# A change to a kernel

A Trainium2 kernel in raw Bass. Each change is traced through the code before it is run; then its result is given, and at the end why.

## The inputs

From the reference program:

~~~python
D_MODEL = 1024
BATCH = 1
SEQ = 256
DEPTH = 2
GRID_W = 64
CTX_LEN = 256
HEAD_DIM = 64
ATTN_WIDTH = D_MODEL // 2
N_Q_HEADS = ATTN_WIDTH // HEAD_DIM
N_KV_HEADS = N_Q_HEADS // 4
GQA_GROUP = N_Q_HEADS // N_KV_HEADS
KV_WIDTH = N_KV_HEADS * HEAD_DIM
POOL_WINDOWS = (2, 4, 8, 16)
N_POOL_GROUPS = len(POOL_WINDOWS)
POOL_WIDTH = D_MODEL // 4
POOL_GROUP = POOL_WIDTH // N_POOL_GROUPS
N_FOURIER_GROUPS = 4
FOURIER_WIDTH = D_MODEL // 4
FOURIER_GROUP = FOURIER_WIDTH // N_FOURIER_GROUPS
MIX_WIDTH = ATTN_WIDTH + POOL_WIDTH + FOURIER_WIDTH
Q_END = ATTN_WIDTH
K_END = Q_END + KV_WIDTH
KV_END = K_END + KV_WIDTH
POOL_END = KV_END + POOL_WIDTH
IN_WIDTH = POOL_END + FOURIER_WIDTH
D_FF = -(-8 * D_MODEL // (3 * 256)) * 256
Q_BLOCK = 128
ROPE_THETA = 10000.0
EPS = 1e-6
CONV_WIDTH = 512
CONV_K = 31
N_HEADS = 8
QK_DIM = 64
V_DIM = 2 * QK_DIM
ATTN_WIDTH_2 = N_HEADS * V_DIM
QK_COLS = N_HEADS * 2 * QK_DIM
D_FF_2 = 4 * D_MODEL
ROPE_BASE = 10000.0
CONV_OFF = 0
def setup_inputs(seed=0):
    out = dict(first_inputs(seed))
    for name, value in second_inputs(seed + 1).items():
        if name != "x":
            out[name + "_2"] = value
    return out
def setup_inputs(seed=0):
    import zlib
    import numpy as np
    out = dict(_drawn_inputs(seed))
    spreads = {}
    factors = {'b_ada': 2.813,
     'g_mix': 5.12,
     'g_ffn': 3.017,
     'q_gain': 8.0,
     'k_gain': 8.0,
     'pool_scale': 7.207,
     'norm1_g_2': 8.0,
     'b_gate_2': 64.0,
     'q_norm_g_2': 28.929,
     'k_norm_g_2': 25.067,
     'lam_q_2': 3.752,
     'lam_k_2': 3.771,
     'attn_norm_g_2': 64.0,
     'b_dw_2': 64.0,
     'conv_ln_g_2': 64.0,
     'conv_ln_b_2': 64.0,
     'norm2_g_2': 6.733}
    for name, (base, spread) in spreads.items():
        noise = np.random.default_rng([zlib.crc32(name.encode()), seed]).standard_normal(out[name].shape)
        drawn = base * np.exp(spread * noise) if base else spread * noise
        out[name] = __import__('jax').numpy.asarray(drawn.astype(out[name].dtype))
    for name, factor in factors.items():
        out[name] = (out[name] * factor).astype(out[name].dtype)
    return out
~~~

## The kernel

This version passes the check below. Parts that the changes do not touch are left out, as marked.

~~~python
from contextlib import ExitStack
import numpy as np
import concourse.bass as bass
from concourse import mybir
P = 128
F32 = mybir.dt.float32
F32R = mybir.dt.float32r
ALU = mybir.AluOpType
ACT = mybir.ActivationFunctionType
AX_X = mybir.AxisListType.X
D = 1024
KD = D // P
NX = 256
NT = 512
HD = 64
FF1 = 2816
FF2 = 4096
CONV_K = 31
PAD = CONV_K // 2
EPS = 1e-6
GRID_W = 64
WINDOWS = (2, 4, 8, 16)
PPAD = 8
RAW = 5
HL = 4
AHEAD = 3
# ... lines 27 to 33 stand in the diff
    def __init__(self, kind=None, i=None, number=None, layer=None, src=None, k0=None, nk=None, n=None, role=None, m=None,
                 gain=None, func=None, dst=None, dst_free=None, other=None, free=None, gate=None, wk0=None, tile=None,
                 k=None, ready=None, mat=None, q=None, slot=None, slot_free=None, norm_done=None, block=None, item=None,
                 bank=None, half=None, which=None, stream=None, what=None, idx=None, h=None, j=None, glu=None, ev=None,
                 first=None, qslot=None, kslot=None, vslot=None, c0=None, keys=None, steps=None, units=None,
                 blocks=None, place=None, total=None, psum=None, sq=None, r=None, made=None,
                 ox=None, todo=None, used=None):
        self.kind, self.i, self.number, self.layer, self.src, self.k0 = kind, i, number, layer, src, k0
        self.nk, self.n, self.role, self.m, self.gain, self.func = nk, n, role, m, gain, func
        self.dst, self.dst_free, self.other, self.free, self.gate, self.wk0 = dst, dst_free, other, free, gate, wk0
        self.tile, self.k, self.ready, self.mat, self.q, self.slot = tile, k, ready, mat, q, slot
        self.slot_free, self.norm_done, self.block, self.item, self.bank, self.half = slot_free, norm_done, block, item, bank, half
        self.which, self.stream, self.what, self.idx, self.h, self.j = which, stream, what, idx, h, j
        self.glu, self.ev, self.first, self.qslot, self.kslot, self.vslot = glu, ev, first, qslot, kslot, vslot
        self.c0, self.keys, self.steps, self.units, self.blocks, self.place = c0, keys, steps, units, blocks, place
        self.todo, self.used = todo, used
        self.quarters, self.folded = {}, False
        self.tail, self.part, self.ahead, self.seam, self.nested, self.square, self.over = False, None, True, None, False, None, "aux"
        self.total, self.psum, self.sq, self.r, self.made, self.ox = total, psum, sq, r, made, ox
VEC = {}
def _columns():
    at = 0
    for layer in range(LAYERS):
        first = layer < 2
        names = [("b_ada", 48), ("g1", 8), ("g2", 8), ("qg", 1), ("kg", 1)]
        names += [("pscale", 2)] if first else [("b_gate", 16), ("og", 1), ("b_dw", 4), ("ln_g", 4), ("ln_b", 4), ("w_dw", 4 * CONV_K)]
        for name, n in names:
            VEC[layer, name] = (at, at + n)
            at += n
    return at
NVEC = _columns()
def hidden_groups(layer):
    n = (FF1 if layer < 2 else FF2) // P
    return [list(range(a, min(a + 8, n))) for a in range(0, n, 8)]
def plan():
    steps, raw, blocks = [], [], []
    third = None
    c = {}
    counts = {}
    last = {}
    used = {}
    def signal(name, n=1):
        c[name] = c.get(name, 0) + n
        return name, c[name]
    def take(resource, slots, release):
        n = used.get(resource, 0)
        used[resource] = n + 1
        slot = n % slots
        before = last.get((resource, slot))
        last[resource, slot] = release
        return slot, before
    def use_aux(s, release=None, over="aux"):
        home = {"aux": ("aux", 0), "sc1": ("sc", 0)}[over]
        s.over = over
        s.aux_value = signal("aux_ready")[1]
        s.aux_free = last.get(home)
        s.rd = last[home] = release or signal("aux_read")
    def step(kind, **kw):
        s = Step(kind=kind, i=counts.get(kind, 0), **kw)
        counts[kind] = s.i + 1
        steps.append(s)
        return s
    def after(name):
        return name, c.get(name, 0)
    def wb(layer, mat, m, src, k0, nk, n, role, part=None, again=None, fold=False, **kw):
        w = again.number if again else len(blocks)
        s = step("wb", number=w, layer=layer, src=src, k0=k0, nk=nk, n=n, role=role, m=m, **kw)
        if again:
            s.src_ready = again.src_ready
        else:
            blocks.append((mat, m, kw.get("wk0", 0), nk))
            s.src_ready = after({"act": "act_ready", "mix": "mix_ready", "conv": "conv_ready"}[src])
        s.part = part
        s.c0 = s.c0 or 0
        s.finished = signal("part_done") if part == 0 else ("wb_done", w + 1)
        s.folded = n == NX and part is None and fold
        release = {"q": "out_act", "v": "out_act", "pool": "out_act", "sg": "out_act", "sig": "out_act"}.get(role, "out_dve")
        if s.folded:
# ... lines 112 to 115 left out
        if third:
            s.out, s.out_free = {"pt": 2, "pv": 3}[third], last.get((third, 0))
# ... lines 118 to 123 left out
    def together(*group, seam=None):
        for a in group:
            a.group = list(group)
            a.seam = seam
    def beside(block, bank="pt"):
# ... lines 129 to 192 left out
    def scores(item):
        item.sc = signal("score_exp")
        _, item.sc_free = take("sc", 1, item.sc)
# ... lines 196 to 206 left out
    def turn_probs(item):
        s = step("T", item=item)
        s.pt = []
        for h in range(2 if item.first else 1):
            ev = signal("pt_read")
            pt, free = take("pt", 2 if item.first or item.layer == 3 else 1, ev)
            pts, pts_free = take("pts", 2, None)
            s.pt.append(Step(bank=pt, free=free, ev=ev, slot=pts, slot_free=pts_free))
        last["e", item.e] = s.pt[-1].ev
        item.pt = s.pt
    def values(item):
        s = step("PV", item=item)
        item.pv_done = signal("pv_done")
        for p in item.pt:
# ... lines 221 to 249 left out
    before = None
# ... lines 251 to 255 left out
        before = None
    def transpose(src, made, v_slot, v_free):
        s = step("tt", src=src, n=made.n, ready=made.rel, slot=v_slot, slot_free=v_free)
        s.ev = signal("pt_read")
        s.pt, s.pt_free = take("pt", 1 if made.layer == 2 else 2, s.ev)
        last[src, 0] = s.ev
        return s
    def ada(layer, bank, half, k, psum="sc"):
        s = step("ada", layer=layer, bank=bank, half=half, k=k, psum=psum)
        s.used = signal("ada_used")
        raw.append(("ada", s))
        home = {"sc": ("sc", 0), "pt": ("pt", 1), "out": ("out", 1)}[psum]
        if (half, k) == (0, 0):
            s.sc_free = last.get(home)
        if (half, k) == (1, KD - 1):
            s.mods = last[home] = signal("mods_read")
            signal("mods_ready")
        return s
# ... lines 274 to 283 left out
    def mod_sums(layer, banks):
        fills, late = [], []
        buffers = {}
        def product(unit, layer, bank, half, k, cond, conds):
            def go():
                s = step("product", layer=layer, bank=bank, half=half, k=k, which=cond)
                if cond == 0:
                    unit.append(s)
                    raw.append(("ada", s))
                s.unit = unit[0]
# ... lines 294 to 296 left out
                if cond == conds - 1:
                    unit[0].used = s.done
# ... lines 299 to 305 left out
        def finish(layer, bank):
            def go():
                s = step("mod", layer=layer, bank=bank, psum="sc", used=last["acc", 1])
# ... lines 309 to 311 left out
        for bank in banks:
            conds = 2 if layer % 2 == 0 or bank == 0 else 1
            for half in range(2):
                for k in range(KD):
                    unit = []
                    for cond in range(conds):
                        fills.append(product(unit, layer, bank, half, k, cond, conds))
                        late = [(n - 1, f) for n, f in late]
                        if late and late[0][0] <= 0:
                            fills.append(late.pop(0)[1])
# ... lines 322 to 324 left out
        for n in range(12):
            late = [(n - 1, f) for n, f in late]
            fills.append(late.pop(0)[1] if late and late[0][0] <= 0 else lambda: None)
# ... lines 328 to 331 left out
    def pump(n):
        for _ in range(min(n, len(waiting))):
            unit = waiting.pop(0)
            ada(*unit, psum="out")
            if unit[2:] == (1, KD - 1):
                break
    def ada_list(layer, banks=range(ADA_BANKS)):
        return [(layer, b, h, k) for b in banks for h in range(2) for k in range(KD)]
# ... lines 340 to 381 left out
    def norm_part(layer, which, c0, n, over, square, act_free, nested=False):
# ... lines 383 to 408 left out
    def tail(make, layer, which, n, grouped=False):
# ... lines 410 to 480 left out
    def ffn(layer, n, fill, seam):
# ... lines 482 to 533 left out
        together(a, b, steps[-1], seam=seam)
# ... lines 535 to 568 left out
    def layer_first(layer, inside, units, r=None, seam=None):
# ... lines 570 to 661 left out
        together(held["k"], held["v"], made["pool", 0], seam=seam)
# ... lines 663 to 692 left out
    def layer_second(layer, seam, ada_head=()):
# ... lines 694 to 699 left out
        def conv_taps(count):
            todo = []
            for _ in range(count):
                left = [t for t in range(len(glu)) if glu[t].role == "glu" and taps_done[t] < CONV_K]
                if not left:
                    break
# ... lines 706 to 799 left out
                held["ot", h] = s
            def low():
                s = step("oxlo", ox=held["ot", h])
                finish_mix(s)
                last["aux", 0] = s.mix
            return [total, scale, turn_back, low]
        conv_gates = []
        def conv_gate_of(m):
            def go():
                s = w("w_gt", m, n, "sig", tile=m)
                s.qg, s.qg_free = take("gate", 4, None)
                if m in (1, 2, 3):
                    s.qg_free = last[("qT", "kT", "v")[m - 1], 0]
                s.qg += 2
                conv_gates.append(s)
            return go
        def conv_product(m):
            def go():
                g = conv_gates[m]
                y = wb(layer, "w_conv_out", m, "conv", 0, 4, n, "yconv", other=g)
                last["gate", g.qg - 2] = y.rel
            return go
        ada_left = list(ada_head)
        q_block, k_block, q_norm, q_done, v_block, k_norm, k_made, k_done, v_turn = head_work(0)
        k_block()
        q_block()
        beside(v_block)
        together(held["k", 0], held["q", 0], held["v", 0], seam=seam)
        conv_gate(0)
        q_norm()
        q_done()
        conv_value(0)
        k_norm()
        k_made()
        v_turn()
        conv_gate(1)
        k_done()
        conv_value(1)
        conv_taps(3)
        for h in range(8):
            its = q_items(False, h % 2, h % 2, h % 2, h, both, (held["kr", h].done, held["qr", h].done, held["vt", h].ev),
                          held["qr", h].norm)
            for it in its:
                it.layer = layer
                it.oslot = h % 2
            def mark(h=h):
                held["o", h - 1] = after("o_ready")
            q_block, k_block, q_norm, q_done, v_block, k_norm, k_made, k_done, v_turn = head_work(h + 1) if h < 7 else [lambda: None] * 9
            total, scale, turn_back, low = out_norm(h - 1) if h else [lambda: None] * 4
            mark = mark if h else lambda: None
            if both:
                groups = [[q_block], [], [mark, q_norm, q_done, k_block], [total], [k_norm, k_made, v_block, k_done],
                          [scale, v_turn], [turn_back, low], []]
            else:
                groups = [[q_block], [k_block, q_norm, q_done], [mark, total, k_norm, k_made, v_block, k_done, scale],
                          [v_turn, turn_back, low]]
            if h < 2:
                if both:
                    groups[2 + 4 * h].append(lambda h=h: conv_gate(2 + h))
                    groups[3 + 4 * h].append(lambda h=h: conv_value(2 + h))
                else:
                    groups[3].append(lambda h=h: conv_pair(2 + h))
            if h == 6:
                groups[-1].append(conv_add)
            if h == 7:
                g, p = conv_gate_of, conv_product
                if both:
                    parts = [[g(0), conv_mean, conv_centre], [conv_squares, g(1), conv_rstd], [conv_scale, g(2)], [g(3)],
                             [p(0), g(4)], [p(1), g(5)], [p(2), g(6)], [p(3), g(7)]]
                else:
                    parts = [[g(0), conv_mean, conv_centre, conv_squares, g(1), conv_rstd], [conv_scale, g(2), g(3)],
                             [p(0), g(4), p(1), g(5)], [p(2), g(6), p(3), g(7)]]
                for a, b in zip(groups, parts):
                    a += b
            if both:
                groups = groups[:4] + [groups[4] + groups[5], groups[6] + groups[7]]
            for j, g in enumerate(groups):
# ... lines 877 to 887 stand in the diff
        attend_last()
        held["o", 7] = after("o_ready")
        total, scale, turn_back, low = out_norm(7)
        total()
        conv_product(4)()
        conv_product(5)()
        scale()
        conv_product(6)()
        conv_product(7)()
        gates = [gate(KD)]
        turn_back()
        low()
        gates.append(gate(KD + 1))
        def merge(y):
            s = step("merge", m=y.m, n=n)
            s.act_free = gates[-1].finished
            s.s_done = y.done
            s.xh = signal("xh_ready")
            signal("act_ready")
        made = []
        for m in range(KD):
            if m > 1:
                gates.append(gate(KD + m))
            if m == KD - 1:
                for y in made[:KD - 2]:
                    merge(y)
            y = product(gates[m], "w_attn_out", m, "mix", KD, "yattn")
            y.by_k = m == 0
            made.append(y)
        for y in made[KD - 2:]:
            merge(y)
        last["cz", 0] = after("act_ready")
        def out(m, n=n, **kw):
            s = wb(layer, "w_out2", m, "act", 0, KD, n, "resid", gate=16, fold=m < KD - 2, **kw)
            s.mods = ("mods_ready", layer * ADA_BANKS + 2)
            return s
        return tail(out, layer, 2, n, grouped=both)
    step("warm", n=12)
    for m in range(KD):
        square = norm_square(m, 0, NT, None)
        square.tail = True
    for w in range(AHEAD):
        step("hi", number=w)
        step("lo", number=w)
    step("lam")
    r = rstd(D, NT, after("square_added"), square=square)
    ada_quarter(0, 0)
    norm_rows(r)
    for k in (1, 2):
        step("warm", n=2)
# ... lines 938 to 946 stand in the diff
    stream, w_at = [], 0
    extra = [e for e in raw if e[0] == "ctx2"]
    def split_upto(n):
        nonlocal w_at
        while w_at < min(n, len(blocks)):
            stream.append(("w", w_at))
            w_at += 1
    for s in steps:
        if s.kind == "hi" and s.number < AHEAD:
            split_upto(s.number + 1)
        elif s.kind == "wb":
            split_upto(s.number + 1 + AHEAD)
            if extra and s.src_ready == ("act_ready", extra[0][1][1]):
                stream.append(extra.pop(0))
        elif s.kind in ("ada", "adq") or s.kind == "product" and s.unit is s:
            s.r = sum(1 for e in stream if e[0] != "ctx2")
            stream.append(("ada", s))
    units = stream
    place = {}
    r = 0
    for e in units:
        if e[0] == "w":
            place[e[1]] = r
        if e[0] != "ctx2":
            r += 1
    return Step(steps=steps, units=units, blocks=blocks, place=place, total=c)
PLAN = plan()
def build(nc, xin, ctx2, vec, cvec, lamv, wsmall, const, stream, out):
    plan_ = PLAN
    steps, blocks, place = plan_.steps, plan_.blocks, plan_.place
    raw_entries = [e for e in plan_.units if e[0] != "ctx2"]
    with ExitStack() as ctx:
        def sb(name, shape, dt=F32):
            return ctx.enter_context(nc.sbuf_tensor(name, shape, dt))
        def bank(name):
            return ctx.enter_context(nc.psum_tensor(name, [P, 512], F32))
        x = sb("x", [P, KD, NT])
        act_both = sb("act", [P, 2, KD, NT], F32R)
        mix_both = sb("mix", [P, 2, KD, NT], F32R)
        act_hi, act_lo = act_both[:, 0, :, :], act_both[:, 1, :, :]
        mix_hi, mix_lo = mix_both[:, 0, :, :], mix_both[:, 1, :, :]
        conv_hi = sb("conv_hi", [P, 4, NT], F32R)
        conv_lo = sb("conv_lo", [P, 4, NT], F32R)
        raw = sb("raw", [P, RAW, UNIT])
        w_hi = sb("w_hi", [P, HL, UNIT], F32R)
        w_lo = sb("w_lo", [P, HL, UNIT], F32R)
        vecs = sb("vecs", [P, NVEC])
        cv = sb("cv", [P, 2, KD, 2])
        lam_in = sb("lam_in", [HD, 2, 4])
        lam_prod = sb("lam_prod", [HD, 4])
        lam_e = sb("lam_e", [P, 4])
        lam_minus = sb("lam_minus", [P, 2])
        small = sb("small", [P, 8, HD])
        consts = sb("consts", [P, const.shape[1]])
        mods = sb("mods", [P, LAYERS, 48, 2])
        eps = sb("eps", [P, 2])
        pick = sb("pick", [P, 3])
        rq = sb("rq", [P, 2, 8])
        q_y = sb("q_y", [P, 8])
        q_ms = sb("q_ms", [P, 8])
        q_sq = sb("q_sq", [P, 8])
        n_y = sb("n_y", [P, 2, 8])
        n_ms = sb("n_ms", [P, 2, 8])
        n_sq = sb("n_sq", [P, 2, 8])
        n_r = sb("n_r", [P, 2, 8])
        stage = sb("stage", [P, 5248])
        q_t = sb("q_t", [P, 2, NT])
        k_t = sb("k_t", [P, 2, NT])
        v_t = sb("v_t", [P, 2, 4, P])
        vf = sb("vf", [P, NT])
        qg = sb("qg", [P, 2, NT])
        sq = sb("sq", [P, NT])
        e_t = sb("e_t", [P, 4, NT])
        p_t = sb("p_t", [P, 2, 4, P])
        o_t = sb("o_t", [P, NT])
        gate_t = sb("gate_t", [P, NT])
        o_ss = sb("o_ss", [P, 2, 4])
        o_ms = sb("o_ms", [P, 2, 4])
        o_y = sb("o_y", [P, 2, 4])
        o_sq = sb("o_sq", [P, 2, 4])
        o_r = sb("o_r", [P, 2, 4])
        turn = sb("turn", [P, NX])
        turned = sb("turned", [P, NX])
        smax = sb("smax", [P, 2, 4])
        ssum = sb("ssum", [P, 2, 4, 2])
        srec = sb("srec", [P, 2, 4])
        outs = [bank("out0"), bank("out1")]
        scores_of = ctx.enter_context(nc.psum_tensor("sc", [P, 2, 512], F32))
        scb = [scores_of[:, 0, :], scores_of[:, 1, :]]
        ptb = [bank("pt0"), bank("pt1")]
        pvb = bank("pv")
        outb = outs + [ptb[0], pvb]
        aux = bank("aux")
        at = [0]
        def part(n):
            at[0] += n
            return consts[:, at[0] - n:at[0]]
        ident, ones, heads = part(P), part(P), part(2)
        rope_c, rope_s = part(NX), part(NX)
        dft = part(2 * 2 * NX).rearrange("p (j n) -> p j n", j=2)
        chan_c, chan_s = part(HD), part(HD)
        inv = part(2 * NX).rearrange("p (i t) -> p i t", i=2)
        row = NX + 2 * PAD
        z_pad = stage[:, 0:8 * row].rearrange("p (t s n) -> p t s n", t=4, s=2)
        z_sum = stage[:, 8 * row:8 * row + 4 * NT].rearrange("p (t n) -> p t n", t=4)
        z_sq = stage[:, 0:4 * NT].rearrange("p (t n) -> p t n", t=4)
        merged = stage[:, 0:KD * NT].rearrange("p (m n) -> p m n", m=KD)
        prow = NX + 2 * PPAD
        p_in = stage[:, 0:4 * prow].rearrange("p (i s n) -> p i s n", i=2, s=2)
        p_out = stage[:, 1088:2112].rearrange("p (i n) -> p i n", i=2)
        f_in = stage[:, 2112:2624]
        f_tok = stage[:, 2624:3136].rearrange("p (t n) -> p t n", t=4)
        f_dft = stage[:, 3136:4160].rearrange("p (c n) -> p c n", c=2)
        p_sum = [stage[:, 4160:4704].rearrange("p (s n) -> p s n", s=2),
                 stage[:, 4704:5248].rearrange("p (s n) -> p s n", s=2)]
        f_chan = o_t
        spare = dft.rearrange("p j n -> p (j n)")
        sq_o = spare[:, 0:NT]
        squares_of = {"sq": sq, "sqo": sq_o, "z": z_sq[:, 0, :]}
        o_rows = [o_t[:, :].rearrange("p (t n) -> p t n", n=P), spare[:, NT:2 * NT].rearrange("p (t n) -> p t n", n=P)]
# ... lines 1067 to 1072 stand in the diff
        def col(layer, name, j=0, n=1):
            a = VEC[layer, name][0] + j
            return vecs[:, a:a + n]
        names = """wb_done part_done out_act out_dve hi_ready lo_ready ada_used mods_read mods_ready square_done square_added
            aux_ready aux_read guess_ready rstd_done xn_ready xc_ready xh_ready act_ready qk_ready windows_done pt_ready pt_read
            scores_done max_ready score_exp p_ready pv_done mix_ready lin_hi hid_hi relu_done half_out tap_done o_ready
            o_mean o_guess ox_ready ox_hi ln_sum ln_sq ln_x ln_h s_done ln_done vec_in cond_in lam_in const_in ctx2_in small_in stored part_mods
            silu_ready sin_ready turn_ready dve_seq act_seq pool_seq bank_zero lam_ready sum_exp q_guess q_norm conv_ready
            product_added mods_summed""".split()
        S = {n: ctx.enter_context(nc.semaphore(n)) for n in names}
        landed = [ctx.enter_context(nc.semaphore(f"landed{j}")) for j in range(RAW)]
        x_in = [ctx.enter_context(nc.semaphore(f"x_in{j}")) for j in range(4)]
        block = ctx.enter_context(nc.Block())
        def wait(eng, what):
            if what is not None and what[1] > 0:
                eng.wait_ge(S[what[0]], what[1])
        def wait_landed(eng, r):
            eng.wait_ge(landed[r % RAW], 16 * (r // RAW + 1))
        def halves(n):
            return range(n // NX)
        last_block = len(blocks)
        @block.sync
        def _(sp):
            sp.dma_start(cv[:, :, :, :], cvec).then_inc(S["cond_in"], 16)
            sp.dma_start(lam_in[:, :, :], lamv).then_inc(S["lam_in"], 16)
            for j in range(4):
                sp.dma_start(x[:, 2 * j:2 * j + 2, :], xin[:, 2 * j:2 * j + 2, :]).then_inc(x_in[j], 16)
                if j == 1:
                    sp.dma_start(consts[:, 0:2 * P + 2], const[:, 0:2 * P + 2]).then_inc(S["const_in"], 16)
            r = 0
            offset = 0
            for kind, what in plan_.units:
                if kind == "ctx2":
                    wait(sp, what)
                    sp.dma_start(x[:, :, NX:NT], ctx2).then_inc(S["ctx2_in"], 16)
                    continue
                if r == AHEAD:
                    sp.dma_start(vecs[:, :], vec).then_inc(S["vec_in"], 16)
                if r == 17 + AHEAD:
                    sp.dma_start(consts[:, 2 * P + 2:], const[:, 2 * P + 2:]).then_inc(S["const_in"], 16)
                    sp.dma_start(small[:, :, :], wsmall).then_inc(S["small_in"], 16)
                if r >= RAW:
                    before = raw_entries[r - RAW]
                    if before[0] == "w":
                        sp.wait_ge(S["lo_ready"], before[1] + 1)
                    else:
                        wait(sp, before[1].used)
                n = UNIT if kind == "ada" else blocks[what][3] * P
                src = stream[offset:offset + P * n].rearrange("(p n) -> p n", p=P)
                sp.dma_start(raw[:, r % RAW, 0:n], src).then_inc(landed[r % RAW], 16)
                offset += P * n
                r += 1
            for s in steps[-KD:]:
                wait(sp, s.rel)
                sp.dma_start(out[s.m * P:(s.m + 1) * P, :], x[:, s.m, 0:NX]).then_inc(S["stored"], 16)
            sp.wait_ge(S["stored"], 16 * KD)
        @block.tensor
        def _(pe):
            seen = {"act": 0, "mix": 0, "conv": 0}
            def need(src, name, value):
                if value > seen[src]:
                    seen[src] = value
                    pe.wait_ge(S[name], value)
            def sum_squares(s):
                wait(pe, s.ready)
                wait(pe, s.aux_free)
                if s.square:
                    wait(pe, s.square.sq_done)
                sums = heads if s.mat == "heads" else ones[:, 0:2]
                to = banks[s.over]
                for t in range(s.n // P):
                    cols = slice(s.c0 + t * P, s.c0 + (t + 1) * P)
                    ins = nc.tensor.matmul(to[:, 2 * t:2 * t + 2], squares_of[s.sq][:, cols], sums, start=True, stop=not s.square)
                    if s.square:
                        ins = nc.tensor.matmul(to[:, 2 * t:2 * t + 2], qg[:, s.square.qg, cols], sums, start=False, stop=True)
                ins.then_inc(S["aux_ready"], 1)
            def spread_rows(s):
                wait(pe, s.r.done)
# ... lines 1151 to 1172 left out
            for s in steps:
                if s.kind == "warm":
                    pe.wait_ge(S["bank_zero"], 3)
                    for _ in range(s.n):
                        nc.tensor.matmul(ptb[0][:, 0:NX], stage[:, 0:P], stage[:, 0:NX], start=True, stop=True)
# ... lines 1178 to 1183 left out
                elif s.kind == "ada":
# ... lines 1185 to 1187 left out
                    ada_bank = ada_banks[s.psum]
# ... lines 1189 to 1203 left out
                elif s.kind == "wb" and s is s.group[0]:
# ... lines 1205 to 1209 left out
                    parts = s.seam.parts if s.seam else []
                    for p, part in enumerate(parts):
                        for k in range(s.nk):
                            if p == 0 and k in s.seam.inside:
                                step = s.seam.inside[k]
# ... lines 1215 to 1235 left out
                    for k in range(0 if parts else s.nk):
                        for unit in s.quarters.get(k, ()):
                            ada_quarter(unit)
# ... lines 1239 to 1270 left out
                elif s.kind == "busy":
                    pe.wait_ge(S["const_in"], 32)
                    for _ in range(s.n):
# ... lines 1274 to 1281 left out
                elif s.kind == "tt":
# ... lines 1283 to 1285 left out
                    for t in range(s.n // P):
                        ins = nc.tensor.transpose(ptb[s.pt][:, t * P:(t + 1) * P], src[:, t * P:(t + 1) * P], ident)
# ... lines 1288 to 1315 left out
                elif s.kind == "S":
# ... lines 1317 to 1322 left out
                    for t in range(it.tiles):
                        queries = slice(it.c0 + t * P, it.c0 + (t + 1) * P)
                        for h in range(2):
                            rows = slice(HD * h, HD * h + HD)
                            ins = nc.tensor.matmul(scb[h][:, t * n:(t + 1) * n], q_t[rows, it.qslot, queries],
                                                   k_t[rows, it.kslot, a:b], start=True, stop=True)
                    ins.then_inc(S["scores_done"], 1)
                elif s.kind == "T":
                    it = s.item
                    wait(pe, it.p_ready)
                    for h, t in enumerate(s.pt):
# ... lines 1334 to 1337 left out
                elif s.kind == "PV":
# ... lines 1339 to 1343 left out
                    for h, t in enumerate(it.pt):
# ... lines 1345 to 1366 left out
        def _(act):
# ... lines 1368 to 1386 left out
            def hidden_hi():
                if held:
                    s = held.pop()
# ... lines 1390 to 1395 left out
            for s in steps:
# ... lines 1397 to 1520 left out
                elif s.kind == "tt":
# ... lines 1522 to 1525 left out
                    nc.scalar.copy(dst[:, 0:nt, :], ptb[s.pt][:, 0:s.n].rearrange("p (t n) -> p t n", n=P)).then_inc(S["pt_read"], 1)
# ... lines 1527 to 1544 left out
                elif s.kind == "T":
                    for t in s.pt:
# ... lines 1547 to 1593 left out
        def _(pool):
# ... lines 1595 to 1625 left out
        def _(dve):
            chain = [0]
            held = []
            def link(ins):
                chain[0] += 1
                ins.then_inc(S["dve_seq"], 1)
                dve.wait_ge(S["dve_seq"], chain[0])
            def split_lo(number):
                if number >= last_block:
                    return
                dve.wait_ge(S["hi_ready"], number + 1)
                n = blocks[number][3] * P
                nc.vector.tensor_tensor(w_lo[:, number % HL, 0:n], raw[:, place[number] % RAW, 0:n],
                                        w_hi[:, number % HL, 0:n].bitcast(F32), ALU.subtract).then_inc(S["lo_ready"], 1)
            due = []
            def split_due(s=None):
                if due:
                    split_lo(due.pop())
                if s is None:
                    return
                if s.layer in (1, 3) and s.role in ("q", "v", "pool", "glu", "sig", "yconv", "yattn"):
                    due.append(s.number + AHEAD)
                else:
                    split_lo(s.number + AHEAD)
            def hidden_lo():
                if held:
                    s = held.pop()
                    dve.wait_ge(S["hid_hi"], s.hi[1])
                    nc.vector.tensor_tensor(mix_lo[:, s.j, 0:s.n], e_t[:, 2 + s.hf, 0:s.n],
                                            mix_hi[:, s.j, 0:s.n].bitcast(F32), ALU.subtract).then_inc(S["mix_ready"], 1)
            for b in range(2):
                nc.vector.memset(scb[b][:, :], 0.0)
            nc.vector.memset(outb[1][:, :], 0.0).then_inc(S["bank_zero"], 1)
            nc.vector.memset(eps[:, 0:1], EPS)
            nc.vector.memset(pick[:, 0:3:2], 0.0)
            nc.vector.memset(pick[:, 1:2], 1.0)
            nc.vector.memset(eps[:, 1:2], HD * EPS).then_inc(S["bank_zero"], 1)
            nc.vector.memset(stage[:, 0:4 * prow], 0.0).then_inc(S["bank_zero"], 1)
            dve.wait_ge(S["lam_in"], 16)
            nc.vector.tensor_tensor(lam_prod[:, :], lam_in[:, 0, :], lam_in[:, 1, :], ALU.mult).then_inc(S["lam_ready"], 1)
            for s in steps:
                if s.kind == "lam":
                    dve.wait_ge(S["vec_in"], 16)
                    for j in range(2):
                        og = col(2 + j, "og")
                        nc.vector.tensor_scalar(og, og, 1.0 - LAM_INIT[j], None, ALU.mult)
                    dve.wait_ge(S["lam_ready"], 3)
                    for j in range(2):
                        minus = lam_minus[:, j:j + 1]
                        link(nc.vector.tensor_tensor(minus, lam_e[:, 2 * j + 1:2 * j + 2], lam_e[:, 2 * j:2 * j + 1], ALU.subtract))
                        link(nc.vector.tensor_scalar(minus, minus, -LAM_INIT[j], None, ALU.add))
                elif s.kind == "adq" and s.k == 3:
                    dve.wait_ge(S["ada_used"], s.used[1])
                    tr = k_t[:, 1, s.q * P:(s.q + 1) * P]
                    nc.vector.transpose(tr, scb[s.half][:, 0:P]).then_inc(S["mods_read"], 1)
                    dve.wait_ge(S["mods_read"], s.mods[1])
                    made = tr.rearrange("p (m j) -> p m j", j=32)
                    m = 2 * s.q
                    wide = lambda name, at: col(0, name, at, 2).rearrange("p (m o) -> p m o", o=1).to_broadcast([P, 2, 2])
                    scale = mods[:, 0, 8 + m:10 + m, :]
                    link(nc.vector.tensor_tensor(scale, made[:, 2:4, 0:2], wide("b_ada", 8 + m), ALU.add))
                    nc.vector.tensor_tensor(mods[:, 0, m:m + 2, :], made[:, 0:2, 0:2], wide("b_ada", m), ALU.add)
                    nc.vector.scalar_tensor_tensor(out=scale, in0=scale, scalar=1.0, in1=wide("g1", m), op0=ALU.add, op1=ALU.mult)\
                        .then_inc(S["part_mods"], 1)
                    if s.q == 3:
                        dve.wait_ge(S["part_mods"], 4)
                        nc.vector.tensor_copy(mods[:, 0, 0:1, 0:1], mods[:, 0, 0:1, 0:1]).then_inc(S["mods_ready"], 1)
                elif s.kind == "product":
                    acc = mod_acc[:, s.half, s.which, :]
                    unit = raw[:, s.unit.r % RAW, :]
                    cond = cv[:, s.layer // 2, s.k, s.which:s.which + 1]
                    dve.wait_ge(S["silu_ready"], 1)
                    wait_landed(dve, s.unit.r)
                    if s.k == 0:
                        wait(dve, s.free)
                        nc.vector.tensor_scalar(acc, unit, cond, None, ALU.mult).then_inc(S["product_added"], 1)
                    else:
                        wait(dve, s.before)
                        nc.vector.scalar_tensor_tensor(out=acc, in0=unit, scalar=cond, in1=acc, op0=ALU.mult, op1=ALU.add)\
                            .then_inc(S["product_added"], 1)
                elif s.kind == "ada":
# ... lines 1707 to 1713 stand in the diff
                    md = mods[:, s.layer, b0:b0 + 16, :]
                    bias = col(s.layer, "b_ada", b0, 16).rearrange("p (m o) -> p m o", o=1).to_broadcast([P, 16, 2])
                    link(nc.vector.tensor_tensor(md, tr.rearrange("p (m j) -> p m j", j=32)[:, :, 0:2], bias, ALU.add))
                    if s.bank == 1:
                        nc.vector.tensor_copy(md[:, 0:1, 0:1], md[:, 0:1, 0:1]).then_inc(S["mods_ready"], 1)
                    else:
                        m0 = 8 if s.bank == 0 else 32
                        g = col(s.layer, "g1" if s.bank == 0 else "g2", 0, 8).rearrange("p (m o) -> p m o", o=1).to_broadcast([P, 8, 2])
                        sc = mods[:, s.layer, m0:m0 + 8, :]
                        nc.vector.scalar_tensor_tensor(out=sc, in0=sc, scalar=1.0, in1=g, op0=ALU.add, op1=ALU.mult)\
                            .then_inc(S["mods_ready"], 1)
                elif s.kind == "wb":
                    ps = outb[s.out][:, 0:s.n]
                    if s.role not in ("hid", "sqr"):
                        hidden_lo()
                        split_due(None if s.role == "resid" else s)
                    if s.folded and s.role != "resid":
                        wait(dve, s.half)
                        t = e_t[:, s.qg if s.role == "sg" else 2 + s.hf, 0:s.n]
                        ins = nc.vector.tensor_tensor(t, ps, t, ALU.add)
                        if s.role == "sg":
                            ins.then_inc(S["out_dve"], 1)
                            continue
                        link(ins)
                        if s.role == "hid":
                            wait(dve, s.other.made)
                            nc.vector.tensor_tensor(t, t, e_t[:, s.other.qg, 0:s.n], ALU.mult).then_inc(S["out_dve"], 1)
                        else:
                            nc.vector.scalar_tensor_tensor(out=t, in0=t, scalar=0.0, in1=t, op0=ALU.max, op1=ALU.mult)\
                                .then_inc(S["out_dve"], 1)
                        hidden_lo()
                        split_due(s)
                        held.append(s)
                    elif s.role == "hid":
                        dve.wait_ge(S["out_act"], s.other.rel[1])
                        wait(dve, s.hf_free)
                        dve.wait_ge(S["wb_done"], s.number + 1)
                        nc.vector.tensor_tensor(e_t[:, 2 + s.hf, 0:s.n], e_t[:, s.other.qg, 0:s.n], ps, ALU.mult).then_inc(S["out_dve"], 1)
                        hidden_lo()
                        split_due(s)
                        held.append(s)
                    elif s.role == "sqr":
                        dve.wait_ge(S["relu_done"], s.relu[1])
                        wait(dve, s.hf_free)
                        nc.vector.tensor_tensor(e_t[:, 2 + s.hf, 0:s.n], e_t[:, s.sg, 0:s.n], ps, ALU.mult).then_inc(S["out_dve"], 1)
                        hidden_lo()
                        split_due(s)
                        held.append(s)
                    elif s.role == "glu":
                        if s.m == 0:
                            for c0 in (0, PAD + NX):
                                link(nc.vector.memset(z_pad[:, :, :, c0:c0 + PAD], 0.0))
                        dve.wait_ge(S["out_act"], s.other.rel[1])
                        dve.wait_ge(S["wb_done"], s.number + 1)
                        nc.vector.tensor_tensor(z_pad[:, s.m, 0:s.n // NX, PAD:PAD + NX],
                                                e_t[:, s.other.qg, 0:s.n].rearrange("p (s n) -> p s n", n=NX),
                                                ps.rearrange("p (s n) -> p s n", n=NX), ALU.mult).then_inc(S["out_dve"], 1)
                    elif s.role == "resid":
                        wait(dve, s.mods)
                        wait(dve, s.finished)
                        wide = min(s.n, NX)
                        for at in range(0, s.n, wide):
                            cols, h = slice(s.c0 + at, s.c0 + at + wide), (s.c0 + at) // NX
                            ins = nc.vector.scalar_tensor_tensor(
                                out=x[:, s.m, cols], in0=ps[:, at:at + wide], scalar=mods[:, s.layer, s.gate + s.m, h:h + 1],
                                in1=x[:, s.m, cols], op0=ALU.mult, op1=ALU.add)
                        if s.folded:
                            link(ins)
                            ins = nc.vector.scalar_tensor_tensor(
                                out=x[:, s.m, cols], in0=outb[s.out][:, NX:NT], scalar=mods[:, s.layer, s.gate + s.m, h:h + 1],
                                in1=x[:, s.m, cols], op0=ALU.mult, op1=ALU.add)
                        ins.then_inc(S["out_dve"], 1)
                        if s.ahead:
                            split_lo(s.number + AHEAD)
                    elif s.role == "yconv":
                        dve.wait_ge(S["out_act"], s.other.rel[1])
                        dve.wait_ge(S["wb_done"], s.number + 1)
                        nc.vector.tensor_tensor(merged[:, s.m, 0:s.n], gate_of[s.other.qg][:, 0:s.n], ps, ALU.mult).then_inc(S["out_dve"], 1)
# ... lines 1792 to 1880 left out
                elif s.kind == "rope":
# ... lines 1882 to 1884 left out
                    dst = (q_t if s.dst == "qT" else k_t)[:, s.slot, 0:s.n]
# ... lines 1886 to 2057 left out
def pack_stream(inputs):
    layer_of = {s.number: s.layer for s in PLAN.steps if s.kind == "wb"}
    parts = []
    for kind, what in PLAN.units:
# ... lines 2062 to 2064 left out
        elif kind == "ada":
# ... lines 2066 to 2097 left out
    parts.append(np.repeat(counts, HD, axis=0).reshape(2, P, NX).transpose(1, 0, 2).reshape(P, -1))
# ... lines 2099 to 2154 left out
~~~

## The check

Each version is built for the chip and then run in the instruction-level simulator with its race detector on. The run must end, and the outputs must be finite and agree with the reference within bounds. A version can fail by a data race, a semaphore race, a deadlock, NaN or inf, wrong values, a read of memory that it has not written, or a refusal by the build. The simulator fills memory that was never written with NaN and refuses most reads of bytes that still belong to an earlier tile.

## Change 1, to the kernel above

~~~diff
--- before.py
+++ after.py
@@ -27,7 +27,6 @@
 UNIT = 1024
 ADA_BANKS = 3
 LAYERS = 4
-UNITS_IN = (1, 2, 2, 2, 2, 2)
 LAM_INIT = [0.8 - 0.6 * float(np.exp(-0.3 * i)) for i in range(2)]
 class Step:
     by_k = False
@@ -877,11 +876,8 @@
                 slots = (7 - h) * len(groups) - j - 1
                 if slots > 0:
                     g.append(lambda slots=slots: conv_taps(taps_due(slots, len(groups))))
-                for _ in range(UNITS_IN[j] if ada_left else 0):
-                    unit = ada_left.pop(0)
-                    g.append(lambda a=unit: ada(*a, psum="pt"))
-                    if unit[2:] == (1, KD - 1) or not ada_left:
-                        break
+                if ada_left and h > 1:
+                    g.append(lambda a=ada_left.pop(0): ada(*a, psum="pt"))
             attend(its, [lambda g=g: [f() for f in g] for g in groups])
             last["kT", h % 2] = after("scores_done")
             last["v", h % 2] = ("pv_done", c.get("pv_done", 0) + 1)
@@ -938,9 +934,9 @@
         ada_quarter(0, k)
     seam = layer_first(0, ada_list(0, [1, 2]), 3, r)
     seam = ffn(0, NT, mod_sums(1, [0, 1, 2]) + mod_sums(2, [0]), seam)
-    seam = layer_first(1, ada_list(2, [1, 2]), 3, seam=seam)
+    seam = layer_first(1, [], 0, seam=seam)
     seam = ffn(1, NX, [], seam)
-    seam = layer_second(2, seam)
+    seam = layer_second(2, seam, ada_list(2, [1, 2]))
     seam = ffn(2, NT, mod_sums(3, [0, 1, 2]), seam)
     seam = layer_second(3, seam)
     ffn(3, NX, [], seam)
@@ -1067,6 +1063,7 @@
         gate_of = [qg[:, 0, :], qg[:, 1, :], gate_t[:, :], q_t[:, 0, :], k_t[:, 0, :],
                    v_t[:, 0, :, :].rearrange("p t n -> p (t n)")]
         mod_acc = stage[:, 1088:5184].rearrange("p (h c n) -> p h c n", h=2, c=2)
+        ada_turn = stage[:, 4336:4848]
         ada_banks = {"sc": scb[0], "pt": ptb[1], "out": outb[1]}
         banks = {"aux": aux, "sc1": scb[1]}
         opposite = [lane ^ 16 for lane in range(32)]
@@ -1707,7 +1704,7 @@
                     split_due()
                 if s.kind == "mod" or s.kind == "ada" and (s.half, s.k) == (1, KD - 1):
                     wait(dve, s.used)
-                    tr = k_t[:, 1, :]
+                    tr = ada_turn if s.psum == "pt" else k_t[:, 1, :]
                     nc.vector.transpose(tr, ada_banks[s.psum][:, :]).then_inc(S["mods_read"], 1)
                     dve.wait_ge(S["mods_read"], s.mods[1])
                     b0 = 16 * s.bank
~~~

### Trace

1. Hunks in the diff's order:
   - `UNITS_IN` is removed.
   - The attention loop of `layer_second` appends at most one `ada(..., psum="pt")` per group, only for `h > 1`. It touches raw slots, `ptb[1]`, `ada_used`, `mods_read` and `mods_ready`.
   - `layer_first(1, ...)` receives `[]` and 0 units, and `layer_second(2, ...)` receives `ada_list(2, [1, 2])`.
   - A view `ada_turn = stage[:, 4336:4848]` is added, 512 fp32 columns with no new allocation.
   - The DVE transpose writes `ada_turn` when `s.psum == "pt"`, and otherwise still `k_t[:, 1, :]`.

2. Are all units issued? `ada_list(2, [1, 2])` has 2 banks x 2 halves x 8 = 32 units. Layer 2 runs on 512 columns: `ffn(2, NT, ...)` follows it and `both` has eight groups merged into `groups[:4] + [4+5] + [6+7]`, six. Heads 2 to 7 give 36 places.
   - h=2 takes units 0 to 5, h=3 takes 6 to 11, and h=4 takes 12 to 15 in j=0..3, which ends bank 1.
   - Bank 2 starts at h=4, j=4. Units 16 and 17 go there, then 18 to 23, 24 to 29, and h=7 takes 30 and 31 at j=0,1.
   - The lambda's default `a=ada_left.pop(0)` is evaluated when the lambda is made, so each lambda keeps its own unit. None are left over, and layer 3 starts from `ada_head=()`.

3. Do the fixed counts of `mods_ready` still match? Layer 0 gives 1 to 3. `mod_sums(1, [0, 1, 2]) + mod_sums(2, [0])` gives 4 to 7. Layer 2 then gives 8 at h=4 and 9 at h=7, and layer 3 gives 10 to 12. This is the former order, only later in time. The residual product uses gate 16, which lies in bank 1, and waits `("mods_ready", layer * ADA_BANKS + 2)` = 8. Both increments precede `out` in every engine's stream. Bank 2 is complete before `ffn(2)`. The counts close.

4. Is `ptb[1]` free in layer 2? The probabilities use `take("pt", 2 if item.first or item.layer == 3 else 1, ev)`, and each second-type item gets `it.layer = layer`, so slot 0 only. `transpose` uses `1 if made.layer == 2 else 2`, again slot 0. The third output bank has `{"pt": 2, "pv": 3}[third]`, and `outb[2]` is `ptb[0]`. The allocation in `out_norm`'s turn-back is left out. All printed users keep bank 1 clear.

5. Is the previous use of `ptb[1]` ordered before the first ada matmul? `home` is `("pt", 1)`, and at `(0, 0)` the unit records `s.sc_free = last.get(home)`, which is the last `pt_read` of a two-slot user in the first-type layers. The PE side of `ada` is omitted, so the wait is not visible, but the field is the one used for `sc` and `out`. At `(1, KD - 1)` the home becomes `mods_read`. Bank 2's unit 16 therefore gets bank 1's transpose as its release. DVE reads only after `wait(dve, s.used)`. The same chain keeps PE and DVE apart in the bank, which the Trainium skill's PSUM page requires per bank and quadrant.

6. Does the full-bank transpose read PSUM nobody wrote? The kernel zeroes `scb[0]`, `scb[1]` and `outb[1]`; `ptb[1]` has no memset. `nc.vector.transpose(tr, ada_banks[s.psum][:, :])` reads 128 partitions x 512 columns, although only `[:, :, 0:2]` of each 32-column block is used. Who wrote the rest?
   - Layers 0 and 1 turn probabilities of both heads of a pair: `for h in range(2 if item.first else 1)` with two slots. Each turn writes 128-column blocks over all 128 partitions.
   - `p_t` is `[P, 2, 4, P]`, so a turn has up to four blocks, 512 columns. The score bank holds `it.tiles` slices of n keys, and two tiles of 256 keys make four blocks.
   - The exact block loop is left out. With a 512-column layer 0, nothing printed leaves part of bank 1 unwritten. Stale finite probabilities land in columns that are not read. The question closes with that small remainder.

7. Does `ada_turn` overlap anything live in layer 2? `row` is 256 + 30 = 286, and `8 * row` is 2288. `z_sum` is `8 * row:8 * row + 4 * NT`, that is 2288 to 4336, exclusive. `z_sq` ends at 2048 and `merged` at 4096. `ada_turn` begins at 4336 and ends at 4848, inside 5248. It touches `z_sum` at the boundary but shares no element. `sq_o` and `o_rows[1]` lie in `dft`, not in `stage`.

8. What of the other views over 4336 to 4848? `p_sum` spans 4160 to 5248 and belongs to first-type layers. Its last use is in layer 1, and all of `ffn(1)` and four heads of layer 2 lie between. That layer's `windows_done` and mix chain must reach the output product and residual on DVE before the stream goes on. `mod_acc` covers 1088 to 5184: `ffn(0)` used it before, and `ffn(2)` writes it after. The last read of `ada_turn` is in `link(nc.vector.tensor_tensor(md, tr..., bias, ALU.add))`, and `link` waits for that instruction's completion. The later product writes are thus ordered. The same link separates bank 1's read from bank 2's transpose.

9. Why not `k_t[:, 1, :]`? In layer 2 odd heads hold keys there, and head 7's slot could be live at such a transpose. The switch `if s.psum == "pt"` avoids this. The remaining `out` and `sc` cases are unchanged, and the `out` case now runs only for layer 0's banks among printed callers. The rearrange with `j=32` gives 16 blocks on the new view too. The transpose is PSUM to SBUF in fp32, aligned to 4 bytes, and its dependent read follows `dve.wait_ge(S["mods_read"], s.mods[1])`.

10. Can the raw ring deadlock? Entry r waits for entry r-5. Before a block s, the stream holds weights through s.number + 3, and DVE's layer 2 `split_due(s)` calls `split_lo(s.number + AHEAD)` at that block since layer 2 does not defer. So every weight before an ada entry gets its lo split at an earlier step. An earlier ada is released by `before[1].used`. One unit per group is a thinner stream than the former table of two. `s.r` and `place` are computed from the new order, and `pack_stream` walks the same `PLAN.units`, so contents and offsets agree. DVE's wait for the last unit depends on PE work preceding it in plan order.

11. What does `layer_first(1, [], 0)` do? `pump` uses `range(min(n, len(waiting)))`, which is empty. The body that consumes `inside` and `units` is left out. Output slots may be allocated differently there, through the same `take` and its release records. No printed line indexes an empty list. `UNITS_IN` has no printed use left.

12. Weighing: no printed fault was found. The riskiest new access is the DVE write of `stage[:, 4336:4848]` during the convolution. It closes on `z_sum` ending exactly at 4336 and on the `link` after the read. The uninitialised part of `ptb[1]` and the hidden layer 1 body are the remaining risks. The forecast is that the version passes.

Verdict before the run: it passes the check (chance of passing: 84 in 100).

### Result

The version passed the check. It also gave the right result on a Trainium2 chip.

## Why change 1 passed

A near version failed with a data race:

~~~text
RaceCondition: Single-core race (core 0)
WRITE(k_t) without proper synchronization with prior op READ(k_t) which is PE instruction #5631, but this WRITE is only synchronized with PE instructions through #5630.
Prior Instruction I-8009 :  PE Matmult wait:S[score_exp]>=29 out=[dt.float32@sc_set:[[1024, 128], [1, 512]]] in=[dt.float32@k_t_set+512:[[1024, 64], [1, 512]], dt.float32@q_t_set+512:[[1024, 64], [1, 128]]] start_tensor_calc=True stop_tensor_calc=True tile_size=(64, 128) tile_position=(0, 0) 
Current Instruction I-22971 : DVE StreamTranspose wait:S[ada_used]>=80 out=[dt.float32@k_t_set+512:[[1024, 128], [1, 512]]] in=[dt.float32@pt1_set:[[512, 128], [1, 512]]]  update:S[mods_read]++1
~~~

From that version to this one:

~~~diff
--- before.py
+++ after.py
@@ -28,5 +28,4 @@
 ADA_BANKS = 3
 LAYERS = 4
-UNITS_IN = (1, 2, 2, 2, 2, 2)
 LAM_INIT = [0.8 - 0.6 * float(np.exp(-0.3 * i)) for i in range(2)]
 class Step:
@@ -878,9 +877,6 @@
                 if slots > 0:
                     g.append(lambda slots=slots: conv_taps(taps_due(slots, len(groups))))
-                for _ in range(UNITS_IN[j] if ada_left else 0):
-                    unit = ada_left.pop(0)
-                    g.append(lambda a=unit: ada(*a, psum="pt"))
-                    if unit[2:] == (1, KD - 1) or not ada_left:
-                        break
+                if ada_left and h > 1:
+                    g.append(lambda a=ada_left.pop(0): ada(*a, psum="pt"))
             attend(its, [lambda g=g: [f() for f in g] for g in groups])
             last["kT", h % 2] = after("scores_done")
@@ -1068,4 +1064,5 @@
                    v_t[:, 0, :, :].rearrange("p t n -> p (t n)")]
         mod_acc = stage[:, 1088:5184].rearrange("p (h c n) -> p h c n", h=2, c=2)
+        ada_turn = stage[:, 4336:4848]
         ada_banks = {"sc": scb[0], "pt": ptb[1], "out": outb[1]}
         banks = {"aux": aux, "sc1": scb[1]}
@@ -1708,5 +1705,5 @@
                 if s.kind == "mod" or s.kind == "ada" and (s.half, s.k) == (1, KD - 1):
                     wait(dve, s.used)
-                    tr = k_t[:, 1, :]
+                    tr = ada_turn if s.psum == "pt" else k_t[:, 1, :]
                     nc.vector.transpose(tr, ada_banks[s.psum][:, :]).then_inc(S["mods_read"], 1)
                     dve.wait_ge(S["mods_read"], s.mods[1])
~~~

The most breakable point is the scratch buffer for the layer 2 ada transpose. It now runs inside `layer_second`, where `k_t` slot 1 holds the rotated keys of odd heads. The line `tr = ada_turn if s.psum == "pt" else k_t[:, 1, :]` sends the 512 columns to `stage[:, 4336:4848]`. `z_sum` ends exactly at 4336, `merged` ends at 4096, and `link` completes the last read of the view before the DVE goes on.

The near version kept `tr = k_t[:, 1, :]`. Its message names that pair: StreamTranspose I-22971 reads `pt1_set` and writes `k_t_set+512`, while PE Matmult I-8009, a 64-row matmul from `k_t_set+512` and `q_t_set+512`, is covered only through #5630, one short of #5631. Before the transpose the DVE waits on `ada_used`, which does not cover the score matmul; its wait on `mods_read` comes only after the transpose. The rule comes from the message: a write must be ordered after the earlier read of its bytes. The overview page of the Trainium skill agrees that engines are ordered only through semaphores.

In the kernel before the change the same `k_t` line stood, but `ada_head` was empty, so no printed call used `psum="pt"` in `layer_second`. The later placement alone would not have been a cure: bank 2 ends at h=7, whose keys use slot 1. That mixture was not run.

The trace in hindsight. The forecast was right. Step 9 decided it by naming odd-head keys in `k_t[:, 1, :]`; step 7 closed the new home, with 2288 + 2048 = 4336.

Step 10 is false at "the former table of two": the table is `(1, 2, 2, 2, 2, 2)`, so the first group had one unit, and before the change `ada_left` was empty, so it issued none. The ring argument does not need it.

The recount of step 2 holds: 32 units, bank 1 ending at h=4 j=3, bank 2 at h=7 j=1. Steps 5, 6, 8 and 11 leaned on left-out lines: the PE wait, the turn's block loop, the order after `p_sum`, and the `layer_first` body. The passing run settles those doubts for this build.

To carry over. When work that uses a borrowed buffer as scratch moves to another phase of a kernel, check who owns that buffer in the new phase, and whether any wait before the scratch write covers the owner's last read.
